# mLSTM layer, then a three-branch gated attention layer, then normalisation

A Trainium2 kernel in Tile, and a series of changes to it. Each change is traced through the code, then its result is given.

`trunk` takes 256 tokens of width 1024 through an mLSTM layer and an attention layer with compressed and two causal branches. Weights stream in through `load_unit`, are split into high and low F32R parts, and PE adds up the partial products in PSUM banks named by tag. ScalarE and VectorE evacuate PSUM, and with Pool they scale, gate and mask; pool `s1` is closed before pool `s2` opens for the second layer. For the compressed branch `compressed` lays probabilities out in `pct`, `vbd` holds the matching values masked per head, and `compressed_part` adds their product onto the other branches in `og`. Tile orders the engines and DMAs by the tiles they access.

## The inputs

The reference program's inputs, by name, type and shape:

~~~text
x: float32 [1, 256, 1024]
ml_norm: float32 [1, 1024]
ml_w_in: float32 [1, 1024, 4096]
ml_conv_w: float32 [1, 4, 2048]
ml_conv_b: float32 [1, 2048]
ml_w_q: float32 [1, 512, 4, 4]
ml_w_k: float32 [1, 512, 4, 4]
ml_w_v: float32 [1, 512, 4, 4]
ml_w_if: float32 [1, 6144, 8]
ml_b_if: float32 [1, 8]
ml_ln_w: float32 [1, 2048]
ml_skip: float32 [1, 2048]
ml_w_out: float32 [1, 2048, 1024]
nsa_norm: float32 [1, 1024]
nsa_w_in: float32 [1, 1024, 3632]
nsa_b_gate: float32 [1, 48]
nsa_cmp_pe: float32 [1, 2, 32, 64]
nsa_cmp_w1: float32 [1, 2, 2048, 128]
nsa_cmp_w2: float32 [1, 2, 128, 64]
nsa_w_out: float32 [1, 1024, 1024]
final_norm: float32 [1024]
~~~

## The kernel

This version passes the check below. Parts that the changes do not touch are left out, as marked.

~~~python
from contextlib import ExitStack
import numpy as np
import concourse.bass as bass
import concourse.tile as tile
from concourse import mybir
from concourse._compat import with_exitstack
F32 = mybir.dt.float32
F32R = mybir.dt.float32r
AF = mybir.ActivationFunctionType
OP = mybir.AluOpType
AX = mybir.AxisListType
PSUM = bass.MemoryType.PSUM
P = 128
S = 256
D = 1024
KT = D // P
NH = 4
DH = 512
H2 = 16
G = 4
NEG = -1e30
F4 = 8
M2 = 5
VA = 2
SC = 7
YM = (1,)
LOOK = 2
PSB = {"ps": 2, "pt": 2, "px": 2, "acc0": 1, "acc1": 1}
WH = 5
WR = 4
PB = 5
PV = 4
ORDER = ("c", "k", "q0", "q1", "s2", "v", "g", "d0")
MORE = 4
CG = 1
GV = ((0, 0, 0),)
NSW = 1
LAG = (0, 4)
LAGS = {1: (0, 1)}
TR = ((0, 0),)
YH = ((3, 1),)
RBA = 3
TV = (('px', 'px'), ('acc0', 'acc1'))
TC = ('px', 'px')
TK = (('acc0', 'px'),) * 3
RE = (1, 0, 1)
KE = (0, 1)
QE = (1, 1)
ZF = 1
ZT = 3
WARM = 9
N0 = 1
SQA = (2, 3)
SQP = ()
EDGES = ((1, 8), (1, 32))
XTH = 2
NOT_POOL = (0, 1, 2, 11)
BOTH = (15, 16)
BY_DMA = [(i, 1) for i in list(range(18)) + list(range(24, 48, 2)) if i not in NOT_POOL] + [(i, 0) for i in BOTH]
WI1 = range(16)
STAGES = "A0 A1 B0 A2 B1 A3 B2 B3"
_C = {}
def _cols(table, items):
    o = 0
    for name, n in items:
        table[name] = (o, o + n)
        o += n
    return o
NC_C = _cols(_C, [
    ("bm", 32), ("maskt", P), ("mask2", 2 * P),
    ("ones", 2), ("cmask", 32), ("cany", 2), ("hmask", 4), ("oh", 512),
])
_A = {}
NC_A = _cols(_A, [
    ("wqk", 128), ("wv", 64), ("wkrep", 256), ("convw", 64), ("convb", 16), ("lnw", 16),
    ("skip", 16), ("bif", 2),
])
_B = {}
NC_B = _cols(_B, [("g", 8), ("pe", 32), ("w2k", P), ("w2v", 64), ("bg", 48)])
def constants():
    c = np.zeros((P, NC_C), np.float32)
    p = np.arange(P)
    def put(name, a):
        lo, hi = _C[name]
        c[:a.shape[0], lo:hi] = a.reshape(a.shape[0], hi - lo)
    put("bm", p[:, None] // 4 == np.arange(32)[None, :])
    oh = np.zeros((64, 4, P))
    for h in range(4):
        oh[h, h] = oh[32 + h, h] = 1.0
    put("oh", oh)
    put("maskt", np.where(p[:, None] > p[None, :], NEG, 0.0))
    m = np.where(p[None, :] > p[:, None], NEG, 0.0)
    put("mask2", np.concatenate([0.0 * m, m], 1))
    put("ones", np.ones((P, 2)))
    tok = lambda a: a.reshape(2, P, -1).transpose(1, 0, 2)
    cc = np.arange(16)
    ok = (cc[None, :] * 16 + 31 <= np.arange(S)[:, None]) & (cc[None, :] < 15)
    put("cmask", tok(np.where(ok, 0.0, NEG)))
    put("cany", tok(ok.any(1, keepdims=True).astype(np.float32)))
    put("hmask", (p // 64 * 2 + p // 16 % 2)[:, None] == np.arange(4)[None, :])
    return c
def rope_rows():
    pos = np.arange(S, dtype=np.float32)
    inv = np.float32(500000.0) ** (-np.arange(0, 16, 2, dtype=np.float32) / np.float32(16))
    ang = (pos[:, None] * inv[None, :].astype(np.float32)).T
    t = np.zeros((2, 64, 2, S), np.float32)
    t[:, :, 0] = 1.0
    t[:, 0:8, 0] = t[:, 8:16, 0] = np.cos(ang)
    t[:, 0:8, 1] = -np.sin(ang)
    t[:, 8:16, 1] = np.sin(ang)
    return t.reshape(P, 2 * S)
def prep(x, ml_norm, ml_w_in, ml_conv_w, ml_conv_b, ml_w_q, ml_w_k, ml_w_v, ml_w_if, ml_b_if,
         ml_ln_w, ml_skip, ml_w_out, nsa_norm, nsa_w_in, nsa_b_gate, nsa_cmp_pe, nsa_cmp_w1,
         nsa_cmp_w2, nsa_w_out, final_norm):
    o = {}
    f = np.float32
    o["x"] = x[0]
    o["xt"] = x[0].T.reshape(KT, P, S).transpose(1, 0, 2).reshape(P, KT * S)
    o["cst"] = constants()
    a = np.zeros((P, NC_A), f)
    def put(dst, tab, name, v):
        lo, hi = tab[name]
        dst[:v.shape[0], lo:hi] = v.reshape(v.shape[0], hi - lo)
    own = lambda w: w[0].reshape(16, 32, 4, 4).transpose(1, 3, 0, 2).reshape(P, 16, 4)
    put(a, _A, "wqk", np.concatenate([own(ml_w_q), own(ml_w_k)], 2))
    put(a, _A, "wv", own(ml_w_v))
    wk = ml_w_k[0].reshape(16, 32, 16).transpose(1, 0, 2)
    put(a, _A, "wkrep", np.repeat(wk[:, None], 4, 1).reshape(P, 256))
    chan = lambda v: v.reshape(-1, P).T
    put(a, _A, "convw", ml_conv_w[0].reshape(4, 16, P).transpose(2, 0, 1))
    put(a, _A, "convb", chan(ml_conv_b[0]))
    put(a, _A, "lnw", chan(ml_ln_w[0]))
    put(a, _A, "skip", chan(ml_skip[0]))
    o["pk0"] = np.concatenate([np.eye(P, dtype=f), chan(ml_norm[0])], 1)
    put(a, _A, "bif", ml_b_if[0].reshape(2, 4).T)
    o["pka"] = a
    wif = np.repeat(ml_w_if[0].reshape(3, 16, 32, 1, 4, 8), 4, 3).transpose(0, 2, 3, 1, 4, 5).reshape(3, P, 16, 4, 8)
    o["wvbd"] = np.zeros((32, 4, 16, 32, 4), f)
    o["wvbd"][np.arange(32), :, :, np.arange(32), :] = own(ml_w_v).reshape(32, 4, 16, 4)
    o["wvbd"] = o["wvbd"].reshape(P, 16, P)
    o["wif"] = np.concatenate([np.stack([wif[0], wif[1]], 2).reshape(P, 1024), wif[2].reshape(P, 512)], 1)
    o["wi1"] = ml_w_in[0].reshape(KT, P, 16, 256).transpose(2, 1, 0, 3).reshape(16 * P, 2048)
    o["wo1"] = ml_w_out[0].reshape(4, 4, P, 2, 512).transpose(3, 0, 2, 1, 4).reshape(8 * P, 2048)
    w = nsa_w_in[0]
    q, kc, vc, ks, vs, kw, vw, z, gl = np.split(w, np.cumsum([1024] + [256] * 6 + [1024]).tolist(), 1)
    def units(m):
        n = m.shape[1]
        return m.reshape(2, 4, P, n).transpose(0, 2, 1, 3).reshape(2 * P, 4 * n)
    cat = lambda *t: np.concatenate(t, 1)
    o["wi2"] = units(cat(kc, vc))
    keys = np.stack([ks.reshape(D, G, 64), kw.reshape(D, G, 64)], 2).reshape(D, 512)
    o["wi2k"] = cat(keys, q).reshape(KT, P, 6, 256).transpose(2, 1, 0, 3).reshape(6 * P, 2048)
# ... lines 153 to 157 left out
    b = np.zeros((P, NC_B), f)
    put(b, _B, "g", chan(nsa_norm[0]))
    put(b, _B, "pe", nsa_cmp_pe[0].reshape(2, 16, P).transpose(2, 0, 1))
    put(b, _B, "w2k", cat(nsa_cmp_w2[0, 0], nsa_cmp_w2[0, 0]))
    put(b, _B, "w2v", nsa_cmp_w2[0, 1])
    put(b, _B, "bg", np.repeat(nsa_b_gate[0][None], P, 0))
    o["pkb"] = b
    o["fng"] = np.repeat(final_norm[None], P, 0)
    return {k: np.ascontiguousarray(v) for k, v in o.items()}
@with_exitstack
def trunk(ctx, tc, a, out, dbg=None):
    nc = tc.nc
    dbg = dbg or {}
    sb = ctx.enter_context(tc.tile_pool(name="sb", bufs=1))
    layer = [ExitStack()]
    pool = [layer[0].enter_context(tc.tile_pool(name="s1", bufs=1))]
    pp = ctx.enter_context(tc.tile_pool(name="pp", bufs=1, space=PSUM))
    uid = [0]
    def tile_of(pl, shape, dt=F32, tag=None, bufs=1, name=None):
        uid[0] += 1
        n = f"{name or tag}_{uid[0]}"
        return pl.tile(shape, dt, tag=tag or n, bufs=bufs, name=n)
    def T(*x, **k):
        return tile_of(pool[0], *x, **k)
    def TS(*x, **k):
        return tile_of(sb, *x, **k)
    def PS(shape=(P, 512), tag="ps", name="ps"):
        uid[0] += 1
        return pp.tile(list(shape), F32, tag=tag, bufs=PSB[tag], name=f"{name}_{uid[0]}")
    f32 = lambda t: t.bitcast(F32)
    V, A, GP, PE = nc.vector, nc.scalar, nc.gpsimd, nc.tensor
    def behind(ins, first):
        tc.add_manual_dep(ins.ins, first.ins.name, mybir.DependencyInfo(mybir.DependencyClass.NoSync, mybir.DependencyReason.DATA), reason="order")
    def split(hi, lo, src):
        A.activation(hi, src, AF.Copy)
        V.tensor_tensor(lo, src, f32(hi), op=OP.subtract)
    pk0 = TS([P, P + KT], name="pk0")
    nc.scalar.dma_start(pk0, a["pk0"])
    xt = [TS([P, 2, 512], name="x") for _ in range(2)]
    xch0 = [T([P, 4, S], tag="zt", bufs=ZT, name="xch0") for _ in range(2)]
    def load_x(i):
        k = slice(2 * i % 4, 2 * i % 4 + 2)
        nc.sync.dma_start(xch0[i // 2][:, k, :].rearrange("p k s -> p (k s)"), a["xt"][:, i * 2 * S:(i + 1) * 2 * S])
    x_cols = lambda tb, kt: xt[kt // 4][:, tb, (kt % 4) * P:(kt % 4 + 1) * P]
    n_res = _C["oh"][0]
    cst = TS([P, n_res], name="cst")
    pka = T([P, NC_A], name="pka")
    pkb = TS([P, NC_B], name="pkb")
    C = lambda n: cst[:, _C[n][0]:_C[n][1]]
    CA = lambda n: pka[:, _A[n][0]:_A[n][1]]
    CB = lambda n: pkb[:, _B[n][0]:_B[n][1]]
    ident = pk0[:, 0:P]
    gain1 = pk0[:, P:]
    def load_unit(src, row, nk, nn):
        hk = nk // 2
        halves = []
        for i in range(2):
            raw = TS([P, hk, nn], tag="wr", bufs=WR)
            hi = TS([P, hk, nn], F32R, tag="wh", bufs=WH)
            lo = TS([P, hk, nn], F32R, tag="wl", bufs=WH)
            parts = 1 if loaded else 2
            for j in range(parts):
                if not loaded:
                    load_x(2 * i + j)
                w = hk // parts
                k = slice(j * w, (j + 1) * w)
                o = i * hk + j * w
                nc.sync.dma_start(raw[:, k, :].rearrange("p k n -> p (k n)"), src[row * P:(row + 1) * P, o * nn:(o + w) * nn])
                A.activation(hi[:, k, :], raw[:, k, :], AF.Copy)
                if (len(loaded), i) in BY_DMA:
                    A.activation(lo[:, k, :], raw[:, k, :], AF.Copy, scale=-1.0)
                    GP.dma_start(out=lo[:, k, :].rearrange("p k n -> p (k n)"), in_=raw[:, k, :].rearrange("p k n -> p (k n)"), accum_op=OP.add)
                else:
                    V.tensor_tensor(lo[:, k, :], raw[:, k, :], f32(hi[:, k, :]), op=OP.subtract)
            halves.append((hi, lo))
        return halves
    plan = [(a["wi1"], i, KT, 256) for i in WI1] + [(a["wo1"], i, 4, 512) for i in range(8)]
# ... lines 235 to 243 left out
    def ahead(n):
        while len(loaded) < min(n, len(plan)):
            loaded.append(load_unit(*plan[len(loaded)]))
    def next_unit(src, row_, nn):
        i = used[0]
        used[0] += 1
        assert plan[i][0] is src and plan[i][1] == row_ and plan[i][3] == nn, (i, row_, nn)
        ahead(i + 1 + LOOK)
        return loaded[i]
# ... lines 253 to 262 left out
    def rstd_of(ms, n, name):
        k = ms.shape[1]
        me = T([P, k], name=name + "me")
        V.tensor_scalar(me, ms, 1.0 / n, 1e-6, op0=OP.mult, op1=OP.add)
        r = T([P, k], name=name)
        GP.tensor_tensor(r, me, mhalf[:, 0:k], op=OP.pow)
        return r
    ahead(N0)
    def transposed(kts, src, gain):
        pss = [PS((P, 2, S), tag=("ps", "pt")[kt // 2 % 2]) for kt in kts[::2]]
        at = lambda kt: pss[(kt - kts[0]) // 2][:, kt % 2, :]
        for tb in range(2):
            for kt in kts:
                PE.transpose(at(kt)[:, tb * P:(tb + 1) * P], src(tb, kt), ident)
        scaled(kts, at, gain)
    def scaled(kts, at, gain):
        for kt in kts:
            A.activation(hh[:, kt, :], at(kt), AF.Copy, scale=gain[:, kt:kt + 1])
            V.scalar_tensor_tensor(hl[:, kt, :], at(kt), gain[:, kt:kt + 1], f32(hh[:, kt, :]),
                                   op0=OP.mult, op1=OP.subtract)
    def new_h():
        return [TS([P, KT, S], F32R, tag="hT", bufs=2) for _ in range(2)]
# ... lines 285 to 293 left out
    def squares(ss, n, tb):
        junk = T([P, 512], tag="sq", bufs=1, name="junk")
        A.activation(junk, xt[n][:, tb, :], AF.Square, accum_out=ss[:, tb, n:n + 1])
    def token_scale(ss, name):
        ms = T([P, 2], name=name + "ms")
        V.tensor_reduce(ms, ss, axis=AX.X, op=OP.add)
        return rstd_of(ms, D, name)
# ... lines 301 to 303 left out
    def token_rows(r, bank, **place):
        dg = T([P, 2, P], name="dg", **place)
        ps = PS((P, S), tag=bank)
        for tb in range(2):
            V.tensor_scalar(dg[:, tb, :], ident, r[:, tb:tb + 1], None, op0=OP.mult)
            last[0] = PE.matmul(ps[:, tb * P:(tb + 1) * P], onesq, dg[:, tb, :], start=True, stop=True)
        return ps, dg
# ... lines 311 to 313 left out
    def norm1():
        V.tensor_tensor(sq1[:, 0, :], sq1[:, 0, :], sq1[:, 1, :], op=OP.add)
        ps = PS((P, 2, 2))
        for tb in range(2):
            sums = PE.matmul(ps[:, tb, :], sq1[:, 0, tb * P:(tb + 1) * P], onesq[:, 0:2], start=True, stop=True)
        V.tensor_copy(rb1, token_rows(rstd_of(ps[:, :, 0], D, "r1"), "ps")[0])
        held[EDGES[0]] = sums
        held[EDGES[1]] = last[0]
        A.activation(rb1h, rb1, AF.Copy, scale=0.5)
# ... lines 323 to 327 left out
    def blockdiag(src, after):
        t = T([P, 4, P], tag="m2", bufs=M2)
        ins = V.tensor_tensor(t.rearrange("p c (n j) -> p c n j", j=4),
                        src[:, :, None, :].to_broadcast([P, 4, 32, 4]), bm, op=OP.mult)
        behind(ins, after)
        return t
# ... lines 334 to 337 left out
        def product(k, c, i):
            hi, lo = halves[k // 4]
            w = (lo if i == 2 else hi)[:, k % 4, c * P:(c + 1) * P]
            m = PE.matmul(ps[:, c, :], w, (hl if i == 1 else hh)[:, k, :], start=(k, c, i) == (0, 0, 0),
                          stop=(k, i) == (KT - 1, 2), skip_group_check=True)
            if (used[0] - 1, done_[0]) in held:
                behind(m, held[used[0] - 1, done_[0]])
            done_[0] += 1
# ... lines 346 to 352 left out
    SG, PG = S + 8, P + 8
# ... lines 354 to 364 left out
            def evac_x(ps, x_=xin[:, 2 * u:2 * u + 2, 3:]):
                scaled_x[h] = V.tensor_tensor(x_, ps, spread(rb1), op=OP.mult)
# ... lines 367 to 376 left out
    def small_weights():
        bdvs = folded["bdv"] = T([P, 16, PG], name="bdv")
        wifs = [T([P, 16, n // 128, 8], tag="zt", bufs=ZT, name="wif") for n in (1024, 512)]
        V.tensor_copy(cst[:, 0:1], sq1[:, 0, 0:1])
        nc.sync.dma_start(cst, a["cst"][:, 0:n_res])
        for t, o_, n in list(zip(wifs, (0, 1024), (1024, 512)))[::-1]:
            V.tensor_copy(t[:, 0, 0, 0:1], sq1[:, 0, 0:1])
            nc.sync.dma_start(t.rearrange("p a b c -> p (a b c)"), a["wif"][:, o_:o_ + n])
        for c, dep in ((slice(0, 4), sq1[:, 0, 0:1]), (slice(4, 16), rb1[:, 0:1])):
            V.tensor_copy(bdvs[:, c.start, 0:1], dep)
            nc.sync.dma_start(bdvs[:, c, 0:P], a["wvbd"][:, c, :])
        folded["wif"] = wifs
    def fold():
# ... lines 390 to 395 left out
        AT = T([P, 16, 4], name="AT")
        V.tensor_reduce(AT, atmp.rearrange("p c i j -> p c j i"), axis=AX.X, op=OP.add)
        def gate_weights(out, wgt, wif, nq):
            tmp = T([P, 16, nq * 4, 8], tag="f4", bufs=F4, name="wtmp")
            V.tensor_tensor(tmp, wif, wgt[:, :, :, None].to_broadcast([P, 16, nq * 4, 8]), op=OP.mult)
            V.tensor_reduce(out, tmp.rearrange("p c i g -> p c g i"), axis=AX.X, op=OP.add)
# ... lines 402 to 453 left out
    def silu_z1(h):
        z = zt_[h] = T([P, 4, S], name="z")
        for u in range(2):
            def evac_z(ps, z=z[:, 2 * u:2 * u + 2, :]):
                V.tensor_tensor(z, ps, spread(rb1), op=OP.mult)
                A.activation(z, z, AF.Silu)
            project_channels(a["wi1"], 8 + 2 * h + u, evac_z)
# ... lines 461 to 468 left out
    def split_v(h):
        vsps.append([T([P, 2, DH], F32R, tag="r4", bufs=8, name="vsp") for _ in range(2)])
        hi, lo = (t.rearrange("p t (c n) -> p t c n", c=4) for t in vsps[h])
        src = vs1[h][:, :, :, 0:P]
        A.activation(hi, src, AF.Copy)
        V.tensor_tensor(lo, src, f32(hi), op=OP.subtract)
# ... lines 475 to 508 left out
    A.activation(negm[0:NH, 0:S], Mr, AF.Copy, scale=-1.0)
    V.scalar_tensor_tensor(negm[32:32 + NH, 0:S], Mr, -1.0, f32(negm[0:NH, 0:S]), op0=OP.mult, op1=OP.subtract)
    for i in (0, 32):
        A.activation(negm[i:i + NH, S:384], f32(negm[i:i + NH, P:S]), AF.Copy)
    m_ = row(0)
    V.tensor_tensor(m_, Fc, Mr, op=OP.add)
    A.activation(gm[32:32 + NH, :], m_, AF.Exp, scale=-1.0)
    gcol = T([P, 2, 64], name="gcol")
    ps = PS((P, 2, 64))
# ... lines 518 to 521 left out
    nc.scalar.dma_start(oh_.rearrange("p h m -> p (h m)"), a["cst"][0:64, n_res:])
    oh = T([64, 4, P], F32R, tag="m2", bufs=M2, name="oh")
    GP.tensor_copy(oh, oh_)
    hns = []
    for h in range(NH):
# ... lines 527 to 530 left out
        wb = wbd[:, 0:384]
        PE.matmul(wb, oh[:, h, :], negm, start=True, stop=False)
        PE.matmul(wbd.rearrange("p (a b) -> p a b", b=P)[:, 0:3:2, :], ident_r, maskt_r, start=False, stop=True)
        w = T([P, 384], tag="sc", bufs=SC)
        A.activation(w[:, 0:S], wb[:, 0:S], AF.Exp, bias=gcol[:, 0, h:h + 1])
        A.activation(w[:, S:384], wb[:, S:384], AF.Exp, bias=gcol[:, 1, h:h + 1])
        V.tensor_tensor(w, w, scs[h], op=OP.mult)
        ws = [T([P, 384], F32R, tag="sc", bufs=SC) for _ in range(2)]
        split(*ws, w)
        w2 = T([P, P], tag="w2", bufs=2, name="w2")
        V.tensor_tensor(w2, w[:, P:S], w[:, S:384], op=OP.add)
        den = wbd[:, 384:388].rearrange("p (t n) -> p t n", t=2)
        num = [PS(tag=t) for t in (("pt", "pt"), ("acc0", "acc1"))[h % 2]]
        for tb in range(2):
            blocks = ((0, 0),) if tb == 0 else ((0, P), (1, S))
            PE.matmul(den[:, tb, :], w2 if tb else w[:, 0:P], C("ones"), start=True, stop=True)
            three = [(jb, o, i, j) for jb, o in blocks for i, j in ((0, 0), (0, 1), (1, 0))]
            for t in three:
# ... lines 549 to 572 left out
        for tb in range(2):
            A.activation(hn[:, tb, :], num[tb], AF.Identity, scale=s[:, tb:tb + 1], bias=nb[:, tb:tb + 1])
        hns.append(hn)
        GP.tensor_tensor(xcs[h], xcs[h], CA("skip")[:, 4 * h:4 * h + 4, None].to_broadcast([P, 4, S]), op=OP.mult)
    lnw = CA("lnw")
    ys = []
    for h in range(NH):
        z = zt_[h] if h in zt_ else T([P, 4, S], tag="zt", bufs=ZT, name="z")
        for u in range(0 if h in zt_ else 2):
            def evac_z(ps, z=z[:, 2 * u:2 * u + 2, :]):
                V.tensor_tensor(z, ps, spread(rb1h), op=OP.mult)
                A.activation(ps, z, AF.Tanh)
                V.scalar_tensor_tensor(z, ps, 1.0, z, op0=OP.add, op1=OP.mult)
            project_channels(a["wi1"], 8 + 2 * h + u, evac_z)
        y = xcs[h]
        for c2 in range(2):
            ps = PS((P, 2, S))
            for c in range(2):
                for tb in range(2):
                    PE.transpose(ps[:, c, tb * P:(tb + 1) * P],
                                 hns[h][:, tb, (2 * c2 + c) * P:(2 * c2 + c + 1) * P], ident)
            for c in range(2):
                k = 2 * c2 + c
                V.scalar_tensor_tensor(y[:, k, :], ps[:, c, :], lnw[:, 4 * h + k:4 * h + k + 1], y[:, k, :],
                                       op0=OP.mult, op1=OP.add)
        (GP if h in YM else V).tensor_tensor(y, y, z, op=OP.mult)
        yh = T([P, 4, S], F32R, tag="r4", bufs=8)
        yl = T([P, 4, S], F32R, tag="r4", bufs=8)
        A.activation(yh, y, AF.Copy)
        V.tensor_tensor(yl, y, f32(yh), op=OP.subtract)
        ys.append((yh, yl))
    def out_project(src, nq, ys, each, order, tags, before=None, merged=False):
        accs, finish = {}, []
        for n, kq in order:
            if before:
                before(n, kq)
            if kq == 0:
                accs[n] = [[(slice(i * w, (i + 1) * w), PS((P, w), tag=t)) for i, t in enumerate(ts)]
                           for ts in tags[n] for w in (512 // len(ts),)]
            halves = next_unit(src, n * nq + kq, 512)
            yh, yl = ys[kq][:2]
            def block(tb, k, part, n=n, kq=kq, halves=halves, yh=yh, yl=yl, which=(0, 1, 2)):
                hi, lo = halves[k // 2]
                lh, ll = (t[:, k, tb * P:(tb + 1) * P] for t in (yh, yl))
                first, last = kq == 0 and k == 0, kq == nq - 1 and k == 3
                cols, acc = part
                three = [(lh, hi), (lh, lo), (ll, hi)]
                if last and (n, tb) not in TR:
                    three = three[::-1]
                for i, (l, r) in enumerate(three):
                    if i not in which:
                        continue
                    PE.matmul(acc, l, r[:, k % 2, cols], start=first and i == 0, stop=last and i == 2)
# ... lines 626 to 649 left out
    def after_block(n, tb, cols):
        squares(ss2, n, tb)
    gain2 = CB("g")
    def before_unit(n, kq):
        nonlocal hh, hl
        if (n, kq) == (1, 1):
            hh, hl = new_h()
            transposed(range(4), x_cols, gain2)
    out_project(a["wo1"], 4, ys, after_block, [(n, kq) for n in range(2) for kq in range(4)],
                [(("acc0",), ("acc1",))] * 2, before_unit)
    if "x1" in dbg:
        for tb in range(2):
            for n in range(2):
                nc.sync.dma_start(dbg["x1"][tb * P:(tb + 1) * P, n * 512:(n + 1) * 512], xt[n][:, tb, :])
        return
    layer[0].close()
    pool[0] = ctx.enter_context(tc.tile_pool(name="s2", bufs=1))
# ... lines 667 to 672 left out
    if RBA & 1:
        A.activation(rb8, ps, AF.Copy, scale=0.125)
    else:
        V.tensor_scalar(rb8, ps, 0.125, None, op0=OP.mult)
    rbh = T([P, S], name="rbh")
    if RBA & 2:
        A.activation(rbh, ps, AF.Copy, scale=0.5)
    else:
        V.tensor_scalar(rbh, ps, 0.5, None, op0=OP.mult)
# ... lines 682 to 684 left out
    def project_tokens(units, nn, tokens, evac, tags=("px", "px")):
        ps = [PS(tag=t) for t in tags]
        for i, (src, r_) in enumerate(units):
            halves = next_unit(src, r_, nn)
            for k0, low in ((0, False), (0, True), (2, False), (2, True)):
                for k in (k0, k0 + 1):
                    kt = 4 * i + k
                    hi, lo = halves[k // 2]
                    for t in range(2):
                        lh, ll = tokens(hh, kt, t), tokens(hl, kt, t)
                        o_ = ps[t][:, 0:nn]
                        if low:
                            PE.matmul(o_, lh, lo[:, k % 2, :], start=False, stop=kt == KT - 1)
                        else:
                            PE.matmul(o_, lh, hi[:, k % 2, :], start=kt == 0, stop=False)
                            PE.matmul(o_, ll, hi[:, k % 2, :], start=False, stop=False)
        for t in range(2):
            evac(t, ps[t][:, 0:nn])
# ... lines 703 to 708 left out
        GP.memset(t, 0.0)
    turn = lambda i: trig[:, i, None, :].to_broadcast([P, 2, S])
    def heads8(row, rbt, out, n, tags=("px", "px")):
        rot = T([P, 4, S], tag="khl", bufs=2, name="rot")
        for u in range(2):
            sw = swaps[(2 * n + u) % NSW]
            o_, r_ = (t[:, 2 * u:2 * u + 2, :] for t in (out, rot))
            project_channels(a["wi2k"], row + u, lambda ps: V.tensor_tensor(o_, ps, spread(rbt), op=OP.mult), tags[u])
            for r in range(2):
                for j in range(2):
                    to, fr = 64 * r + 8 * j, 64 * r + 8 - 8 * j
                    nc.sync.dma_start(sw[to:to + 8], o_[fr:fr + 8])
            (GP, V)[RE[0]].tensor_tensor(r_, o_, turn(0), op=OP.mult)
            (GP, V)[RE[1]].tensor_tensor(sw, sw, turn(1), op=OP.mult)
            (GP, V)[RE[2]].tensor_tensor(r_, r_, sw, op=OP.add)
        return rot
    half = lambda t, r: t[64 * r:64 * r + 64]
    ka, kb = (T([P, G, 2, S], F32R, name=n) for n in ("ka", "kb"))
    def keys():
        rot = heads8(0, rb, T([P, 4, S], tag="khl", bufs=2, name="kraw"), 0, TK[0])
        for br in range(2):
            for r in (br, 1 - br):
                A.activation(half(ka, r)[:, :, br, :], half(rot, br), AF.Copy)
            for r in range(2):
                (GP, V)[KE[r]].tensor_tensor(half(kb, r)[:, :, br, :], half(rot, br), f32(half(ka, br)[:, :, br, :]), op=OP.subtract)
    qts, qus = [], []
    def queries(hc):
        qu = T([P, 4, S], tag="qu", bufs=2, name="qu")
        rot = heads8(2 + 2 * hc, rb8, qu, 1 + hc, TK[1 + hc])
        qt = [T([P, 4, S], F32R, tag="qt", bufs=4, name="qt") for _ in range(2)]
        for r in range(2):
            A.activation(half(qt[r], r), half(rot, r), AF.Copy)
            (GP, V)[QE[r]].tensor_tensor(half(qt[r], 1 - r), half(rot, r), f32(half(qt[r], r)), op=OP.subtract)
        qts.append(qt)
        qus.append(qu)
    gt = T([P, 2, 48], name="gt")
    gv = gt.rearrange("p t (h k) -> p t h k", k=3)
    def scores(g, c2):
        pr = {}
        sums = T([P, 2, 2, 2], tag="sums", bufs=4)
        for kk in range(2):
            for tb in range(2):
                w_ = P * (tb + 1)
                ps = PS((P, 2, S))
                o_ = ps[:, :, 0:w_]
                lq = qts[g // 2][kk][:, 2 * (g % 2) + c2, tb * P:(tb + 1) * P]
                PE.matmul(o_, lq, ka[:, g, :, 0:w_], start=True, stop=False)
                PE.matmul(o_, lq, kb[:, g, :, 0:w_], start=False, stop=True)
                nm = T([P, 2], tag="nm", bufs=4)
                p_ = T([P, 2, w_], tag=f"p{tb}", bufs=PB, name="p_")
                for br in range(2):
                    V.tensor_tensor_reduce(p_[:, br, :], ps[:, br, 0:w_], causal[:, S - w_:S], scale=-1.0, scalar=3e38,
                                           op0=OP.add, op1=OP.min, accum_out=nm[:, br:br + 1])
                    A.activation(p_[:, br, :], p_[:, br, :], AF.Exp, scale=-1.0, bias=nm[:, br:br + 1],
                                 accum_out=sums[:, kk, tb, br:br + 1])
                pr[kk, tb] = p_
        return pr, sums
    def gated(g, c2, pr_sums):
        pr, sums = pr_sums
        V.reciprocal(sums, sums)
        for (kk, tb), p_ in pr.items():
            for br in range(2):
                (V if (kk, tb, br) in GV else GP).tensor_scalar(p_[:, br, :], p_[:, br, :], sums[:, kk, tb, br:br + 1],
                                 gv[:, tb, 4 * g + 2 * c2 + kk, br + 1:br + 2], op0=OP.mult, op1=OP.mult)
        return pr
    def values(g, pr):
        two = g == G - 1
        ogs = [PS((P, 1, S), tag=f"acc{c2}") for c2 in range(2)] if two else [PS((P, 2, S), tag="acc0")]
        def gate(og, n, o):
            y = T([P, n, S], tag="y", name="y")
            og = og.rearrange("p (n s) -> p n s", n=n) if len(og.shape) == 2 else og
            o2 = o + 2 * (g % 2)
            for c in ((slice(0, P), slice(P, S)) if (g, o) in YH else (slice(0, S),)):
                V.tensor_tensor(y[:, :, c], og[:, :, c], zs[g][:, o:o + n, c], op=OP.mult)
                split(*(t[:, o2:o2 + n, c] for t in ys2[g // 2]), y[:, :, c])
        def compressed_part(og, c2, stop):
            for i in range(2):
                PE.matmul(og, vbd[i][:, g, 2 * c2:2 * c2 + 2, :].rearrange("p r d -> p (r d)"),
                          pct[g // 2][:, g % 2, :, :].rearrange("p t c -> p (t c)"),
                          start=False, stop=stop and i == 1, skip_group_check=True)
        for c2 in range(2):
            og = ogs[c2][:, 0, :] if two else ogs[0][:, c2, :]
            pt0 = [T([P, 2, S], tag="pv", bufs=PV, name="pt0") for _ in range(2)]
            pt1 = T([P, 2, 2, P], tag="pv", bufs=PV, name="pt1")
            for br in range(2):
                pt = PS((P, 2, S), tag="pt")
                for kk in range(2):
                    for tb in range(2):
                        PE.transpose(pt[:, kk, tb * P:(tb + 1) * P], pr[c2][kk, tb][:, br, 0:P], ident)
                if br == 0:
                    A.activation(pt0[br], pt, AF.Copy)
                else:
                    V.tensor_copy(pt0[br], pt)
            pt = PS((P, 2, 2, P), tag="pt")
            for br in range(2):
                for kk in range(2):
                    PE.transpose(pt[:, br, kk, :], pr[c2][kk, 1][:, br, P:S], ident)
            A.activation(pt1, pt, AF.Copy)
            for br in range(2):
                for r in range(2):
                    PE.matmul(og[64 * r:64 * r + 64, :], vv[:, 0, br, g, :], pt0[br][:, r, :],
                              start=(two or c2 == 0) and br == 0, stop=False, skip_group_check=True)
            for br in range(2):
                for r in range(2):
                    PE.matmul(og[64 * r:64 * r + 64, P:S], vv[:, 1, br, g, :], pt1[:, br, r, :],
                              start=False, stop=False, skip_group_check=True)
            if two:
                compressed_part(og, c2, True)
                gate(ogs[c2], 1, c2)
        if not two:
            for c2 in range(2):
                compressed_part(ogs[0][:, c2, :], c2, c2 == 1)
            gate(ogs[0], 2, 0)
    def silu_z(g):
        z = T([P, 2, S], tag="z", bufs=4, name="z2")
        def evac(ps):
            V.tensor_tensor(z, ps, spread(rbh), op=OP.mult)
            A.activation(ps, z, AF.Tanh)
            V.scalar_tensor_tensor(z, ps, 1.0, z, op0=OP.add, op1=OP.mult)
        project_channels(a["wi2z"], g, evac)
        zs.append(z)
    zs, pct = [], []
    pairs = [(g, c2) for g in range(G) for c2 in range(2)]
    pr = {}
    gc = T([P, 2, H2], name="gc")
    kcb = T([P, G, 2, 16], name="kcb")
    vbd = [T([P, G, 4, 64], F32R, name="vbd") for _ in range(2)]
    vv = T([P, 2, 2, G, 64], name="vv")
    gl = T([P, 2, 48], name="gl")
    def values_gates():
        for br in range(2):
            def evac_v(tb, ps, br=br):
                A.activation(vv[:, tb, br, :, :].rearrange("p g d -> p (g d)"), ps[:, 0:256], AF.Copy, scale=r2[:, tb:tb + 1])
                V.tensor_scalar(gl[:, tb, 24 * br:24 * br + 24], ps[:, 256:280], r2[:, tb:tb + 1], None, op0=OP.mult)
            project_tokens([(a["wi2v"], 2 * br), (a["wi2v"], 2 * br + 1)], 280, blocks, evac_v,
                           tags=TV[br])
        V.tensor_tensor(gt, gl, CB("bg")[:, None, :].to_broadcast([P, 2, 48]), op=OP.add)
        A.activation(gt, gt, AF.Exp, scale=-1.0)
        V.tensor_scalar(gt, gt, 1.0, None, op0=OP.add)
        V.reciprocal(gt, gt)
        V.tensor_tensor(gc, gv[:, :, :, 0], C("cany")[:, :, None].to_broadcast([P, 2, H2]), op=OP.mult)
    def compressed_keys_values():
        cs = T([P, 2, G, 2, 64], tag="khl", bufs=2, name="cs")
        project_tokens([(a["wi2"], 0), (a["wi2"], 1)], 512, parity,
                       lambda t, ps: A.activation(cs[:, :, :, t, :], ps.rearrange("p (v g d) -> p v g d", v=2, g=G), AF.Copy,
                                                  scale=rp[:, t:t + 1]), tags=TC)
        w1t = []
        for kv in range(2):
# ... lines 857 to 863 left out
        for kv in range(2):
            ps = PS((P, G, P), tag="pt")
            for g in range(G):
                PE.transpose(ps[:, g, :], cs[:, kv, g, :, :].rearrange("p r d -> p (r d)"), ident)
            f = T([P, 16, G, 16], tag=("cf", "qt")[kv], bufs=(1, 4)[kv], name="fl")
            fs.append(f)
            GP.memset(f, 0.0)
# ... lines 871 to 879 left out
        h1 = T([P, P], tag="t1", bufs=3, name="h1")
        V.tensor_copy(h1, hps)
        he = T([P, P], tag="t1", bufs=3, name="he")
        A.activation(he, hps, AF.Exp, scale=-1.0)
        V.tensor_scalar(he, he, 1.0, None, op0=OP.add)
        V.reciprocal(he, he)
        V.tensor_tensor(h1, h1, he, op=OP.mult)
        h1T = T([P, P], tag="t1", bufs=3, name="h1T")
        ps = PS((P, P), tag="acc1")
        PE.transpose(ps, h1, ident)
        V.tensor_copy(h1T, ps)
        GP.memset(kcb, 0.0)
        ps = PS((P, G, 16), tag="acc1")
        PE.matmul(ps.rearrange("p g c -> p (g c)"), CB("w2k"), h1T[:, 0:64], start=True, stop=True)
        for r in range(2):
            V.tensor_copy(kcb[64 * r:64 * r + 64, :, r, :], ps[64 * r:64 * r + 64, :, :])
        h1r = T([P, G, 8, 16], tag="cf", name="h1r")
        V.tensor_copy(h1r, h1T[:, 64:128].rearrange("p (g c) -> p g c", g=G)[:, :, None, :].to_broadcast([P, G, 8, 16]))
        ps = PS((P, G, 64), tag="acc1")
        for g in range(G):
            PE.matmul(ps[:, g, :], h1r[:, g, :, :].rearrange("p h c -> p (h c)"), CB("w2v"), start=True, stop=True)
        for r in range(4):
            mine = C("hmask")[:, r:r + 1]
            hi, lo = (t[:, :, r, :] for t in vbd)
            A.activation(hi, ps, AF.Copy, scale=mine)
            V.scalar_tensor_tensor(lo, ps, mine, f32(hi), op0=OP.mult, op1=OP.subtract)
    cmv = C("cmask").rearrange("p (t c) -> p t c", t=2)
    def compressed(hc):
        pct.append(T([P, 2, 2, P], F32R, name="pct"))
        ps = PS((P, S), tag="acc1")
        for m in range(4):
            PE.matmul(ps[32 * m:32 * m + 32, :], kcb[:, 2 * hc + m // 2, :, :].rearrange("p r c -> p (r c)"),
                      qus[hc][:, m, :], start=True, stop=True)
        st = T([P, S], tag="p0", bufs=PB, name="st")
        A.activation(st, ps, AF.Copy)
        ps = PS((P, 2, 8, 16), tag="acc1")
        for tb in range(2):
            PE.transpose(ps[:, tb, :, :].rearrange("p h c -> p (h c)"), st[:, tb * P:(tb + 1) * P], ident)
        sh = [P, 2, 8, 16]
        pc = T(sh, tag="pc")
        V.tensor_tensor(pc, ps, cmv[:, :, None, :].to_broadcast(sh), op=OP.add)
        mx = T([P, 2, 8], tag="pcm")
        bx = mx[:, :, :, None].to_broadcast(sh)
        V.tensor_reduce(mx, pc, axis=AX.X, op=OP.max)
        V.tensor_tensor(pc, pc, bx, op=OP.subtract)
        A.activation(pc, pc, AF.Exp)
        V.tensor_reduce(mx, pc, axis=AX.X, op=OP.add)
        V.reciprocal(mx, mx)
        V.tensor_tensor(mx, mx, gc[:, :, 8 * hc:8 * hc + 8], op=OP.mult)
        V.tensor_tensor(pc, pc, bx, op=OP.mult)
        ph = T([P, 8, 2, 32], F32R, tag="cf", name="ph")
        pairs_ = pc.rearrange("p t (m r) c -> p (t m) (r c)", r=2)
        A.activation(ph[:, :, 0, :], pairs_, AF.Copy)
        V.tensor_tensor(ph[:, :, 1, :], pairs_, f32(ph[:, :, 0, :]), op=OP.subtract)
        pt = PS((P, 2, 2, P), tag="acc1").bitcast(F32R)
        for tb in range(2):
            for m in range(2):
                PE.transpose(pt[:, m, tb, :], ph[:, 4 * tb + 2 * m:4 * tb + 2 * m + 2, :, :].rearrange("p m q c -> p (m q c)"), ident_r)
        A.activation(pct[hc], pt, AF.Copy)
    done = 0
    def ahead_scores(n, now):
        nonlocal done
        for pair in pairs[done:n]:
            pr[pair] = scores(*pair)
            if now:
                pr[pair] = gated(*pair, pr[pair])
        done = max(done, n)
    ungated = 0
    for step in ORDER:
        if step == "k":
            keys()
        elif step in ("q0", "q1"):
            queries(int(step[1]))
        elif step == "v":
            values_gates()
        elif step == "c":
            compressed_keys_values()
        elif step in ("d0", "d1"):
            compressed(int(step[1]))
# ... lines 959 to 978 left out
    def after_block2(n, tb, cols):
        x_ = xt[n][:, tb, :]
        junk = PS(tag="pt", name="junk")
        A.activation(junk, x_, AF.Square, scale=1 / 32, accum_out=ss3[:, tb, n:n + 1])
        part = lambda i: ss3[:, tb, i:i + 1]
        if n == 0:
# ... lines 985 to 992 left out
        GP.tensor_tensor(r3, part(1), mhalf[:, 0:1], op=OP.pow)
        rows_ = slice(tb * P, (tb + 1) * P)
        o_ = T([P, 512], tag="p1", bufs=PB, name="o")
        A.activation(o_, xg[tb], AF.Copy, scale=r3)
        nc.scalar.dma_start(out[rows_, 0:512], o_)
        o_ = T([P, 512], tag="p1", bufs=PB, name="o")
        V.scalar_tensor_tensor(o_, x_, r3, fng[:, 1, :], op0=OP.mult, op1=OP.mult)
        nc.sync.dma_start(out[rows_, 512:1024], o_)
    out_project(a["wo2"], 2, ys2, after_block2, [(0, 0), (1, 0), (0, 1), (1, 1)], [(("px",), ("px",)), (("ps",), ("ps",))], merged=True)
_OUT = ((S, D), "float32")
def kernel(**inputs):
# ... lines 1004 to 1011 left out
    for name, v in arrays.items():
        feed[f"in_{name}_dram"] = v
        args[name] = nc.dram_tensor(f"in_{name}_dram", v.shape, _mybir.dt.from_np(v.dtype), kind="ExternalInput").ap()
    out = nc.dram_tensor("out_0_dram", _OUT[0], _mybir.dt.from_np(np.dtype(_OUT[1])), kind="ExternalOutput").ap()
# ... lines 1016 to 1020 left out
~~~

## The check

Each version is built for the chip and then run in the instruction-level simulator with its race detector on. The run must end, and the outputs must be finite and agree with the reference within bounds. A version can fail by a data race (a PSUM bank conflict among them), a semaphore race, a deadlock, NaN or inf, wrong values, a read of memory that it has not written, or a refusal by the build. The simulator fills memory that was never written with NaN and refuses most reads of bytes that still belong to an earlier tile. Tile gives a tile its slot at its first write; tiles of one tag take their slots in the order in which the code first writes them, while other ready work may be reordered; a deadlock over slots is found when the kernel is built.

## Change 1, to the kernel above

~~~diff
--- before.py
+++ after.py
@@ -898,7 +898,7 @@
         ps = PS((P, G, 64), tag="acc1")
         for g in range(G):
             PE.matmul(ps[:, g, :], h1r[:, g, :, :].rearrange("p h c -> p (h c)"), CB("w2v"), start=True, stop=True)
-        for r in range(4):
+        for r in range(2):
             mine = C("hmask")[:, r:r + 1]
             hi, lo = (t[:, :, r, :] for t in vbd)
             A.activation(hi, ps, AF.Copy, scale=mine)
~~~

The loop that fills `vbd` from `ps`, scaled by columns of `hmask`, now runs for two values of `r` instead of four, while the shape of `vbd` and `compressed_part` stay as they were. Two things are to be checked: whether the `hmask` columns in use cover every head row that `pct` holds, and whether every block of `vbd` that `compressed_part` reads has been written.

`constants()` sets column `r` of `hmask` where `p // 64 * 2 + p // 16 % 2` equals `r`. In `compressed` each transpose flattens `ph` as `(m q c)`, so a row of `pct` is 64 times the pair, plus 32 for the low part, plus 16 times the head in the pair, plus the position. Columns 0 and 1 select rows 0 to 63, the first pair. Rows 64 to 127 need columns 2 and 3, which the loop does not reach.

Each `vbd` tile is `[P, G, 4, 64]`, and the loop now writes `t[:, :, r, :]` for `r` 0 and 1. `compressed_part` reads `2 * c2:2 * c2 + 2`, which is blocks 0 and 1 for `c2` 0 and blocks 2 and 3 for `c2` 1. With `two` false, `values` calls it for both, and the call for `c2` 1 starts with `vbd[0]`. Pool `s2` opened after `layer[0].close()`, in SBUF that `s1` tiles such as `bdv` had held. Blocks 2 and 3 were never taken over by a write of `vbd`, so that read is refused.

Verdict: it reads memory that it has not written, or goes out of bounds.

Result: the version read memory that it had not written, or went out of bounds.

~~~text
RuntimeError: Attempt to read data for sbuf tensor vbd_385_2198 (id: 316) accessed memory that's potentially conflicting with
  - bdv_46_239 (line 179, id: 47)
~~~

## Change 2, to the kernel above

~~~diff
--- before.py
+++ after.py
@@ -44,7 +44,6 @@
 TC = ('px', 'px')
 TK = (('acc0', 'px'),) * 3
 RE = (1, 0, 1)
-KE = (0, 1)
 QE = (1, 1)
 ZF = 1
 ZT = 3
@@ -68,7 +67,7 @@
     return o
 NC_C = _cols(_C, [
     ("bm", 32), ("maskt", P), ("mask2", 2 * P),
-    ("ones", 2), ("cmask", 32), ("cany", 2), ("hmask", 4), ("oh", 512),
+    ("ones", 2), ("cmask", 32), ("cany", 2), ("hmask", 2), ("oh", 512),
 ])
 _A = {}
 NC_A = _cols(_A, [
@@ -97,7 +96,7 @@
     ok = (cc[None, :] * 16 + 31 <= np.arange(S)[:, None]) & (cc[None, :] < 15)
     put("cmask", tok(np.where(ok, 0.0, NEG)))
     put("cany", tok(ok.any(1, keepdims=True).astype(np.float32)))
-    put("hmask", (p // 64 * 2 + p // 16 % 2)[:, None] == np.arange(4)[None, :])
+    put("hmask", (p // 16 % 2)[:, None] == np.arange(2)[None, :])
     return c
 def rope_rows():
     pos = np.arange(S, dtype=np.float32)
@@ -727,10 +726,12 @@
     def keys():
         rot = heads8(0, rb, T([P, 4, S], tag="khl", bufs=2, name="kraw"), 0, TK[0])
         for br in range(2):
-            for r in (br, 1 - br):
-                A.activation(half(ka, r)[:, :, br, :], half(rot, br), AF.Copy)
-            for r in range(2):
-                (GP, V)[KE[r]].tensor_tensor(half(kb, r)[:, :, br, :], half(rot, br), f32(half(ka, br)[:, :, br, :]), op=OP.subtract)
+            own, other = half(ka, br)[:, :, br, :], half(ka, 1 - br)[:, :, br, :]
+            A.activation(own, half(rot, br), AF.Copy)
+            nc.sync.dma_start(f32(other), f32(own))
+            lo, other = half(kb, br)[:, :, br, :], half(kb, 1 - br)[:, :, br, :]
+            V.tensor_tensor(lo, half(rot, br), f32(own), op=OP.subtract)
+            nc.sync.dma_start(f32(other), f32(lo))
     qts, qus = [], []
     def queries(hc):
         qu = T([P, 4, S], tag="qu", bufs=2, name="qu")
@@ -783,8 +784,9 @@
                 split(*(t[:, o2:o2 + n, c] for t in ys2[g // 2]), y[:, :, c])
         def compressed_part(og, c2, stop):
             for i in range(2):
-                PE.matmul(og, vbd[i][:, g, 2 * c2:2 * c2 + 2, :].rearrange("p r d -> p (r d)"),
-                          pct[g // 2][:, g % 2, :, :].rearrange("p t c -> p (t c)"),
+                pair_ = slice(64 * c2, 64 * c2 + 64)
+                PE.matmul(og, vbd[i][pair_, g, :, :].rearrange("p r d -> p (r d)"),
+                          pct[g // 2][pair_, g % 2, :, :].rearrange("p t c -> p (t c)"),
                           start=False, stop=stop and i == 1, skip_group_check=True)
         for c2 in range(2):
             og = ogs[c2][:, 0, :] if two else ogs[0][:, c2, :]
@@ -832,7 +834,7 @@
     pr = {}
     gc = T([P, 2, H2], name="gc")
     kcb = T([P, G, 2, 16], name="kcb")
-    vbd = [T([P, G, 4, 64], F32R, name="vbd") for _ in range(2)]
+    vbd = [T([P, G, 2, 64], F32R, name="vbd") for _ in range(2)]
     vv = T([P, 2, 2, G, 64], name="vv")
     gl = T([P, 2, 48], name="gl")
     def values_gates():
@@ -898,7 +900,7 @@
         ps = PS((P, G, 64), tag="acc1")
         for g in range(G):
             PE.matmul(ps[:, g, :], h1r[:, g, :, :].rearrange("p h c -> p (h c)"), CB("w2v"), start=True, stop=True)
-        for r in range(4):
+        for r in range(2):
             mine = C("hmask")[:, r:r + 1]
             hi, lo = (t[:, :, r, :] for t in vbd)
             A.activation(hi, ps, AF.Copy, scale=mine)
~~~

`hmask` and `vbd` shrink to two blocks, `compressed_part` contracts over 64 partitions per `c2`, and `keys` fills the second halves of `ka` and `kb` by DMA. Two things are to be checked: whether rows `pair_` of `pct` and `vbd` hold exactly that pair's heads in matching order, and whether each half of `ka` and `kb` holds the right branch's values before `scores` reads it.

Each transpose in `compressed` flattens `ph` as `(m q c)`, so rows `pair_` of `pct` are the high and low parts of pair `c2`, 16 rows per head in each part. `p // 16 % 2` keeps each head's rows in its own block of `vbd`, so the heads match. In `keys`, an engine writes half `br` of `ka` and `kb`, and a DMA copies those bytes to half `1 - br`; `scores` depends on both writes. Both places hold.

The bank decides. With `two` false, `ogs` is one `PS((P, 2, S), tag="acc0")`: 2 × 256 fp32 words, one 2 KiB bank. For `c2` 0 the operands start at partition 0, for `c2` 1 at partition 64, so they are different row tiles of the PE array, and both write partitions 0 to 127. The last matmul for `c2` 0 and the first for `c2` 1 follow each other on PE's queue with no wait between. The Trainium skill, "PSUM — Partial Sum Buffer", leaves it to software to keep different row tiles off one bank at a time. These two matmuls race on `ogs[0]`.

Verdict: it fails with a data race.

Result: the version failed with a data race.

~~~text
PsumBankConflict: PSUM bank conflict (core 0): PE WRITE(ps_598_3360) and the earlier PE WRITE(ps_598_3360) both use PSUM bank 5, partitions 0-31, and nothing orders them: the earlier instruction is PE instruction #1857 and engine PE is only synchronized with PE instructions through #1842. PSUM collision: two Tensor Engine matmuls from different row tiles (stationary operands at SBUF partitions 0 and 64, tiling mode 64x128) write the same PSUM bank quadrant (partitions 0-127 and 0-127) without ordering. The PE array runs different row tiles of one tiling mode concurrently; on trn2 this is NRT error 1004 (PSUM_COLLISION) at 4 or more fp32 columns per matmul and silently wrong sums at 1-2 columns. Order the two with a semaphore wait, or put them on different banks. (neuron-cc's scheduler fences such pairs, in a pass concourse does not run; Tile serializes the accesses to each PSUM bank.)
[cut]
~~~

## Change 3, to the kernel above

~~~diff
--- before.py
+++ after.py
@@ -44,7 +44,6 @@
 TC = ('px', 'px')
 TK = (('acc0', 'px'),) * 3
 RE = (1, 0, 1)
-KE = (0, 1)
 QE = (1, 1)
 ZF = 1
 ZT = 3
@@ -727,10 +726,12 @@
     def keys():
         rot = heads8(0, rb, T([P, 4, S], tag="khl", bufs=2, name="kraw"), 0, TK[0])
         for br in range(2):
-            for r in (br, 1 - br):
-                A.activation(half(ka, r)[:, :, br, :], half(rot, br), AF.Copy)
-            for r in range(2):
-                (GP, V)[KE[r]].tensor_tensor(half(kb, r)[:, :, br, :], half(rot, br), f32(half(ka, br)[:, :, br, :]), op=OP.subtract)
+            own, other = half(ka, br)[:, :, br, :], half(ka, 1 - br)[:, :, br, :]
+            A.activation(own, half(rot, br), AF.Copy)
+            nc.sync.dma_start(f32(other), f32(own))
+            lo, other = half(kb, br)[:, :, br, :], half(kb, 1 - br)[:, :, br, :]
+            V.tensor_tensor(lo, half(rot, br), f32(own), op=OP.subtract)
+            nc.sync.dma_start(f32(other), f32(lo))
     qts, qus = [], []
     def queries(hc):
         qu = T([P, 4, S], tag="qu", bufs=2, name="qu")
~~~

In `keys`, each branch is computed once into its own half of `ka` and `kb`, and a `nc.sync` DMA through `f32` views copies it to the other half, replacing the engine writes there. Two things are to be checked: whether the DMA copies preserve the rounded bits that the F32R matmuls need, and whether both halves of `ka` and `kb` are complete for every `br` before `scores` reads them.

`own` of `ka` is written by `A.activation` into an F32R tile and `lo` of `kb` by `V.tensor_tensor` into another, so rounding happens at those writes. Each DMA has `f32` on both sides, so source and destination have one dtype and the bytes move unchanged. The Trainium skill, "DMA: Bandwidth & Descriptors", counts a float32r destination as a cast, which a DMA from `nc.sync` cannot do; the views avoid that. The other half receives the same rounded bits.

For `br` 0, `own` is partitions 0 to 63 of slice 0 and `other` is partitions 64 to 127 of slice 0. For `br` 1, `own` is partitions 64 to 127 of slice 1 and `other` is partitions 0 to 63 of slice 1. That is all four quarters of `ka`, and the same four of `kb`, each holding branch `br` as the replaced writes did.

`scores` reads `ka[:, g, :, 0:w_]` and `kb[:, g, :, 0:w_]`, which overlap the DMA destinations, so Tile makes PE wait for those DMAs' completion. Both halves are complete.

Verdict: it passes the check.

Result: the version passed the check.

## Change 4, on top of change 3

~~~diff
--- before.py
+++ after.py
@@ -899,7 +899,7 @@
         ps = PS((P, G, 64), tag="acc1")
         for g in range(G):
             PE.matmul(ps[:, g, :], h1r[:, g, :, :].rearrange("p h c -> p (h c)"), CB("w2v"), start=True, stop=True)
-        for r in range(4):
+        for r in range(2):
             mine = C("hmask")[:, r:r + 1]
             hi, lo = (t[:, :, r, :] for t in vbd)
             A.activation(hi, ps, AF.Copy, scale=mine)
~~~

The loop that writes the masked high and low parts into `vbd` now covers `r` 0 and 1 only; `vbd` keeps four blocks and `hmask` four columns. Two things are to be checked: whether the slice `2 * c2:2 * c2 + 2` in `compressed_part` reads only written blocks of `vbd`, and whether the `hmask` columns left in use match the heads in the rows of `pct`.

`vbd` is allocated as two tiles `[P, G, 4, 64]`, and the shortened loop fills `t[:, :, 0, :]` and `t[:, :, 1, :]` of each. `compressed_part` slices `2 * c2:2 * c2 + 2`. For `c2` 0 that is blocks 0 and 1, both filled. For `c2` 1 it is blocks 2 and 3: 2 × 64 words of each group that the loop leaves alone.

`values` reaches `c2` 1 for every group, and its matmul with `i` 0 reads `vbd[0]` first. The pool `s2` that holds `vbd` was entered after `layer[0].close()` gave up `s1`, whose tiles, `bdv` among them, occupied that SBUF. The two blocks have no write of their own tile, so the simulator refuses PE's read.

`hmask` column `r` marks rows with `p // 64 * 2 + p // 16 % 2` equal to `r`. Since `ph` is flattened as `(m q c)`, rows 0 to 63 of `pct` are the first pair and rows 64 to 127 the second. Columns 0 and 1 fit the first pair only; the second pair has no masked values at all.

Verdict: it reads memory that it has not written, or goes out of bounds.

Result: the version read memory that it had not written, or went out of bounds.

~~~text
RuntimeError: Attempt to read data for sbuf tensor vbd_385_2198 (id: 316) accessed memory that's potentially conflicting with
  - bdv_46_239 (line 178, id: 47)
~~~

## Change 5, on top of change 3

~~~diff
--- before.py
+++ after.py
@@ -96,7 +96,6 @@
     ok = (cc[None, :] * 16 + 31 <= np.arange(S)[:, None]) & (cc[None, :] < 15)
     put("cmask", tok(np.where(ok, 0.0, NEG)))
     put("cany", tok(ok.any(1, keepdims=True).astype(np.float32)))
-    put("hmask", (p // 64 * 2 + p // 16 % 2)[:, None] == np.arange(4)[None, :])
     return c
 def rope_rows():
     pos = np.arange(S, dtype=np.float32)
~~~

The `put` call that stores the head mask in `constants()` is removed, while the `hmask` entry in the column table and its uses stay. Two things are to be checked: whether the columns behind `hmask` in `c` still offset the entries after them correctly, and whether `C("hmask")` supplies the scale that each block of `vbd` needs to keep its own head's rows.

`_C` is built by `_cols` from the name list, which still has `("hmask", 4)`, and `put` writes each array at its own `lo:hi`. Dropping one call moves nothing: `oh` keeps its start, `n_res` keeps its value, and the DMA into `cst` copies the same columns. The offsets of all other entries are correct.

The array starts as `np.zeros((P, NC_C), np.float32)`, so the four `hmask` columns now hold 0.0 in all 128 rows. In `compressed_keys_values`, `mine` is such a column. `A.activation(hi, ps, AF.Copy, scale=mine)` writes zeros, and `lo` becomes `ps` times 0 minus 0. All four blocks of both `vbd` tiles are written, so no read meets unwritten memory, yet every value is zero.

`compressed_part` then adds zero to `og` for every group and both `c2`. `pct` still carries probabilities times the gate `gc`, and `cany` is 1 for tokens 31 to 255, so for 225 of 256 tokens a whole gated branch is missing from the sum. The outputs are finite and wrong.

Verdict: it gives wrong values.

Result: the version gave wrong values.

~~~text
output 0 (1, 256, 1024): relative error 4.437e-01 (under 2e-2 is asked for); farthest at (0, 183, 573): -11.379728317260742 for 7.384008884429932
~~~

## Change 6, on top of change 3

~~~diff
--- before.py
+++ after.py
@@ -928,14 +928,14 @@
         V.reciprocal(mx, mx)
         V.tensor_tensor(mx, mx, gc[:, :, 8 * hc:8 * hc + 8], op=OP.mult)
         V.tensor_tensor(pc, pc, bx, op=OP.mult)
-        ph = T([P, 8, 2, 32], F32R, tag="cf", name="ph")
-        pairs_ = pc.rearrange("p t (m r) c -> p (t m) (r c)", r=2)
-        A.activation(ph[:, :, 0, :], pairs_, AF.Copy)
-        V.tensor_tensor(ph[:, :, 1, :], pairs_, f32(ph[:, :, 0, :]), op=OP.subtract)
+        ph = T([P, 16, 2, 16], F32R, tag="cf", name="ph")
+        heads_ = pc.rearrange("p t n c -> p (t n) c")
+        A.activation(ph[:, :, 0, :], heads_, AF.Copy)
+        V.tensor_tensor(ph[:, :, 1, :], heads_, f32(ph[:, :, 0, :]), op=OP.subtract)
         pt = PS((P, 2, 2, P), tag="acc1").bitcast(F32R)
         for tb in range(2):
             for m in range(2):
-                PE.transpose(pt[:, m, tb, :], ph[:, 4 * tb + 2 * m:4 * tb + 2 * m + 2, :, :].rearrange("p m q c -> p (m q c)"), ident_r)
+                PE.transpose(pt[:, m, tb, :], ph[:, 8 * tb + 4 * m:8 * tb + 4 * m + 4, :, :].rearrange("p n q c -> p (n q c)"), ident_r)
         A.activation(pct[hc], pt, AF.Copy)
     done = 0
     def ahead_scores(n, now):
~~~

`ph` is reshaped from eight head pairs to sixteen heads, so its high and low parts alternate per head, and the transposes slice four heads at a time. Two things are to be checked: whether each slice of `ph` supplies the 128 columns of the right `tb` and group, and whether the resulting row order of `pct` agrees with the rows that `hmask` selects for each block of `vbd`.

`heads_` flattens `pc` as `(t n)`, so head `n` of block `tb` is entry `8 * tb + n` of `ph`. The slice from `8 * tb + 4 * m` takes four entries, the four heads of group `m`, and 4 heads × 2 parts × 16 positions is 128 columns. Each transpose gets the right token block and group.

The flattening is now `(n q c)`, so a row of `pct` is 32 times the head, plus 16 for the low part, plus the position. `hmask` is unchanged: column `r` marks rows where `p // 64 * 2 + p // 16 % 2` is `r`. Column 0 marks rows 0 to 15 and 32 to 47, which are now the high parts of heads 0 and 1. Column 1 marks rows 16 to 31 and 48 to 63, now their low parts. Columns 2 and 3 do the same to heads 2 and 3.

In `compressed_part`, block 0 of `vbd` thus puts the sum of two heads' compressed outputs into head 0's rows of `og`, and block 1 leaves head 1 only rounding remainders. Every group's compressed branch is wrong, so the values are.

Verdict: it gives wrong values.

Result: the version gave wrong values.

~~~text
output 0 (1, 256, 1024): relative error 4.197e-01 (under 2e-2 is asked for); farthest at (0, 190, 694): 16.500972747802734 for -3.7638766765594482
~~~
